# A change to a kernel

A Trainium2 kernel in raw Bass. Each change is traced through the code before it is run; then its result is given, and at the end why.

## The inputs

From the reference program:

~~~python
D_MODEL = 1024
BATCH = 1
SEQ = 256
DEPTH = 2
HEAD_DIM = 64
MOBA_HEADS = 8
SWA_HEADS = 8
SWA_KV_HEADS = 2
MOBA_WIDTH = MOBA_HEADS * HEAD_DIM
SWA_WIDTH = SWA_HEADS * HEAD_DIM
SWA_KV_WIDTH = SWA_KV_HEADS * HEAD_DIM
MIX_WIDTH = MOBA_WIDTH + SWA_WIDTH
IN_WIDTH = 3 * MOBA_WIDTH + SWA_WIDTH + 2 * SWA_KV_WIDTH
MOBA_BLOCK = 256
MOBA_TOPK = 3
MOBA_Q_CHUNK = 32
SWA_WINDOW = 128
D_FF = -(-8 * D_MODEL // (3 * 256)) * 256
ROPE_THETA = 10000.0
EPS = 1e-6
NEG_INF = -1e30
SPLIT_OFFSETS = [MOBA_WIDTH, 2 * MOBA_WIDTH, 3 * MOBA_WIDTH,
                 3 * MOBA_WIDTH + SWA_WIDTH, 3 * MOBA_WIDTH + SWA_WIDTH + SWA_KV_WIDTH]
kernel_name = "hymba_moba_swa_sink_sandwich_trunk"
_drawn_inputs = setup_inputs
def setup_inputs(seed: int = 0) -> dict:
    key = jax.random.key(seed)
    ks = jax.random.split(key, 16)
    f32 = jnp.float32
    def nrm(k, shape, scale):
        return jax.random.normal(k, shape, f32) * scale
    def gain(k, width):
        return 1.0 + 0.05 * jax.random.normal(k, (DEPTH, width), f32)
    return {
        "x": jax.random.normal(ks[0], (BATCH, SEQ, D_MODEL), f32),
        "w_in": nrm(ks[1], (DEPTH, D_MODEL, IN_WIDTH), D_MODEL ** -0.5),
        "b_in": nrm(ks[2], (DEPTH, IN_WIDTH), 0.02),
        "w_out": nrm(ks[3], (DEPTH, MIX_WIDTH, D_MODEL), MIX_WIDTH ** -0.5),
        "g_attn_pre": gain(ks[4], D_MODEL),
        "g_attn_post": gain(ks[5], D_MODEL),
        "g_moba_out": gain(ks[6], MOBA_WIDTH),
        "g_swa_out": gain(ks[7], SWA_WIDTH),
        "attn_sinks": nrm(ks[8], (DEPTH, SWA_HEADS), 0.5),
        "g_ffn_pre": gain(ks[9], D_MODEL),
        "g_ffn_post": gain(ks[10], D_MODEL),
        "w_gate": nrm(ks[11], (DEPTH, D_MODEL, D_FF), D_MODEL ** -0.5),
        "w_up": nrm(ks[12], (DEPTH, D_MODEL, D_FF), D_MODEL ** -0.5),
        "w_down": nrm(ks[13], (DEPTH, D_FF, D_MODEL), D_FF ** -0.5),
    }
def setup_inputs(seed=0):
    import zlib
    import numpy as np
    out = dict(_drawn_inputs(seed))
    spreads = {}
    factors = {'attn_sinks': 3.348}
    for name, (base, spread) in spreads.items():
        noise = np.random.default_rng([zlib.crc32(name.encode()), seed]).standard_normal(out[name].shape)
        drawn = base * np.exp(spread * noise) if base else spread * noise
        out[name] = __import__('jax').numpy.asarray(drawn.astype(out[name].dtype))
    for name, factor in factors.items():
        out[name] = (out[name] * factor).astype(out[name].dtype)
    return out
~~~

## The kernel

This version passes the check below. Parts that the changes do not touch are left out, as marked.

~~~python
from contextlib import ExitStack
import concourse.bass as bass
from concourse import mybir
F32 = mybir.dt.float32
F32R = mybir.dt.float32r
BF16 = mybir.dt.bfloat16
ACT = mybir.ActivationFunctionType
ALU = mybir.AluOpType
AX = mybir.AxisListType
P = 128
D = 1024
T = 2
SEQ = P * T
HEAD = 64
HEADS = 8
GROUP = HEADS * HEAD
KV = 2 * HEAD
IN = 4 * GROUP + 2 * KV
FF = 2816
BANK = 512
SCALE = HEAD ** -0.5
EPS = 1e-6
NEG = -1e30
MOBA, SWA = 0, 1
BLOCK = 2048
BLOCKS = [("in", 0, 8, 3 * GROUP + GROUP, 256)]
for col in (3 * GROUP, GROUP, 0, 2 * GROUP):
    BLOCKS += [("in", k, 4, col, BANK) for k in (0, 4)]
FIRST_OUT = len(BLOCKS)
BLOCKS += [("out", k, 4, col, BANK) for k in (4, 0) for col in (0, BANK)]
FIRST_FFN = len(BLOCKS)
FFN_CHUNKS = -(-FF // BANK)
# ... lines 33 to 35 left out
FIRST_DOWN = len(BLOCKS)
KF = FF // P
KF_OWN = 20
BLOCKS += [("down", k, 2, 0, D) for k in range(0, KF, 2)]
NB = len(BLOCKS)
PROJ_COLS = [(4 * GROUP, 256), (3 * GROUP, BANK), (GROUP, BANK), (0, BANK), (2 * GROUP, BANK)]
RAW = 3
SLOTS = 4
SKIP_AT = 38
def slot(b, slots=SLOTS):
    return b % slots if b < SKIP_AT else (b - NB) % slots
def before(b, slots=SLOTS):
    c = b - 1
    while slot(c % NB, slots) != slot(b, slots):
        c -= 1
    return c
def freed_by(b):
    needs = [max(before(x) for x in range(c + 1)) for c in range(NB)]
    return [c for c in range(NB) if needs[c] == b]
def completes(b, t):
    m, k0, nk, col, n = BLOCKS[b]
    if m == "down":
        return [("down", t, c) for c in range(2)] if k0 + nk == KF else []
    if m == "out":
        return [("out", t, col // BANK)] if k0 == 0 else []
    if k0 + nk < D // P:
        return []
    return [("proj", (b + 1) // 2, t)] if m == "in" else [(m, col // BANK, t)]
ROUNDS = [(0, (0, 1, 2, 3)), (1, (0, 1)), (1, (2, 3))]
class Order:
    def __init__(self, names):
        self.names = list(names)
        self.at = {n: i for i, n in enumerate(self.names)}
        self.n = len(self.names)
        self.said = 0
    def tick(self, name):
        assert self.names[self.said % self.n] == name, (self.names[self.said % self.n], name)
        self.said += 1
    def before(self, L, name):
        return L * self.n + self.at[name]
    def done(self, L, name):
        return L * self.n + self.at[name] + 1
HOLDS = [[] for _ in range(8)]
# ... lines 79 to 103 left out
BANK_OF = {name: b for b in range(8) for name in HOLDS[b]}
def trunk(nc, x_in, w_in, b_in, w_out, g_attn_pre, g_attn_post, g_moba, g_swa, sinks_in,
          g_ffn_pre, g_ffn_post, w_gate, w_up, w_down, cos_in, sin_in, out):
    depth = w_in.shape[0]
    weights = {"in": w_in, "out": w_out, "gate": w_gate, "up": w_up, "down": w_down}
    with ExitStack() as ctx:
        def sb(name, shape, dt=F32):
            return ctx.enter_context(nc.sbuf_tensor(name, shape, dt))
        def sem(name):
            return ctx.enter_context(nc.semaphore(name))
# ... lines 114 to 121 left out
        gain_b = sb("gain_b", [P, D])
# ... lines 123 to 130 left out
        silu = [work[:, 6 + t, :] for t in range(T)]
# ... lines 132 to 146 left out
        ss_y, rstd_y = norms[:, 4:8].rearrange("p (t c) -> p t c", t=T), norms[:, 8:10]
# ... lines 148 to 151 left out
        bank = [ctx.enter_context(nc.psum_tensor(f"bank{b}", [P, BANK], F32)) for b in range(8)]
# ... lines 153 to 160 left out
        places_free = sem("places_free")
        out_done = sem("out_done")
        const_ready = sem("const_ready")
        hi_ready = sem("hi_ready")
        lo_ready = sem("lo_ready")
        block_used = sem("block_used")
        full = [sem(f"full{b}") for b in range(8)]
        drained = [sem(f"drained{b}") for b in range(8)]
        hiT_ready = sem("hiT_ready")
        x_ready = sem("x_ready")
        rows_ready = sem("rows_ready")
        squares_x = sem("squares_x")
        rstd_x_ready = sem("rstd_x_ready")
        squares_y = sem("squares_y")
        rstd_y_ready = sem("rstd_y_ready")
        rotated = sem("rotated")
        max_ready = sem("max_ready")
        sink_arg_ready = sem("sink_arg_ready")
        sink_exp_ready = sem("sink_exp_ready")
        probsT_used = sem("probsT_used")
        o_ready = sem("o_ready")
        rstd_o_ready = sem("rstd_o_ready")
        o_scaled = sem("o_scaled")
        eps_added = sem("eps_added")
        pool_step = sem("pool_step")
        dve_step = sem("dve_step")
        HELD = [Order(names) for names in HOLDS]
        RAW_IN = [Order([b for b in range(NB) if slot(b, RAW) == n]) for n in range(RAW)]
        USED = Order([b for b in range(NB) if not completes(b, T - 1)])
        tiles = [(ph, t) for ph in range(2) for t in range(T)]
        X_READY, ROWS, SQ_X, R_X, R_Y = (Order(tiles) for _ in range(5))
        SQ_Y = Order([(ph, t, c) for ph, t in tiles for c in range(2)])
        groups = [(SWA, 0), (SWA, 1), (MOBA, 0), (MOBA, 1)]
        O_READY, R_O, O_SCALED = (Order(groups) for _ in range(3))
        ROTATED = Order([(0, 0), (1, 0), (0, 1), (1, 1), (2, 0), (2, 1), (3, 0), (3, 1)])
        rounds = [(g, r) for g in (SWA, MOBA) for r in range(3)]
        MAX = Order(rounds)
        PV = Order([(g, r, j) for g, r in rounds for j in range(2) if r == 1 or j == 0])
        SINK_ARG, SINK_EXP = Order([0, 1]), Order([0, 1])
        HIT = Order([("ht", 0, 0, 0), ("ht", 0, 0, 1), ("ht", 0, 1, 0), ("ht", 0, 1, 1), ("mix", SWA, 0),
                     ("mix", SWA, 1), ("mix", MOBA, 0), ("mix", MOBA, 1), ("ht", 1, 0, 0), ("ht", 1, 0, 1),
                     ("ht", 1, 1, 0), ("ht", 1, 1, 1)] + [("ft", c, t) for c in range(FFN_CHUNKS) for t in range(T)])
        def transposed(name):
            if name[0] == "ht":
                return actT, 4 * name[3], 4, name[2]
            if name[0] == "mix":
                return actT, 4 * name[1], 4, name[2]
            if 4 * name[1] < KF_OWN:
                return fT, 4 * name[1], 4, name[2]
            return actT, 4 * name[1] - KF_OWN, KF - 4 * name[1], name[2]
        def tokens(t):
            return slice(t * P, (t + 1) * P)
        def broadcast(row, width):
            return row.rearrange("(a n) -> a n", a=1).broadcast_to([P, width])
        block = ctx.enter_context(nc.Block())
        @block.sync
        def _(sp):
            def place_free(sem, count):
                sp.wait_ge(sem, count)
                sp.sem_inc(places_free, 1)
            def load_block(L, b, wait=True):
                m, k, nk, col, n = BLOCKS[b]
                r = slot(b, RAW)
                if wait:
                    place_free(lo_ready, L * NB + before(b, RAW) + 1)
                sp.dma_start(raw[:, r, :].rearrange("p (k n) -> p k n", k=nk),
                             weights[m][L, k * P:(k + nk) * P, col:col + n].rearrange("(k p) n -> p k n", p=P)
                             ).then_inc(raw_in[r], 16)
            def load_bias(L, ci):
                col, n = PROJ_COLS[ci]
                sp.dma_start(bias[:, ci % 2, 0:n], broadcast(b_in[L, col:col + n], n)).then_inc(bias_in[ci % 2], 16)
            def load_sinks(L):
                sp.dma_start(sinks[:].rearrange("p j i -> p (j i)"), broadcast(sinks_in[L], HEADS)
                             ).then_inc(sinks_loaded, 16)
            def projected(L, ci, t):
                name = ("proj", ci, t)
                place_free(drained[BANK_OF[name]], HELD[BANK_OF[name]].done(L, name) + 1)
            sp.dma_start(x[:, 0, :], x_in[0, 0:P, :]).then_inc(x_in_done[0], 16)
            sp.dma_start(gain_a[:], broadcast(g_attn_pre[0], D)).then_inc(gain_a_in, 16)
            load_block(0, 0, wait=False)
            load_block(0, 1, wait=False)
            load_block(0, 2, wait=False)
            load_bias(0, 0)
            sp.dma_start(x[:, 1, :], x_in[0, P:SEQ, :]).then_inc(x_in_done[1], 16)
            load_block(0, 3)
            sp.dma_start(cos[:], cos_in.rearrange("(t p) n -> p t n", p=P)).then_inc(tables_in, 16)
            sp.dma_start(sin[:], sin_in.rearrange("(t p) n -> p t n", p=P)).then_inc(tables_in, 16)
            load_sinks(0)
            load_bias(0, 1)
            for L in range(depth):
                for b in range(RAW + 1, NB):
                    load_block(L, b)
                    if b == 6:
                        place_free(rows_ready, ROWS.done(L, (0, 1)))
                        sp.dma_start(gain_a[:, 0:GROUP], broadcast(g_moba[L], GROUP)).then_inc(gain_a_in, 16)
                        sp.dma_start(gain_a[:, GROUP:D], broadcast(g_swa[L], GROUP)).then_inc(gain_a_in, 16)
                        sp.dma_start(gain_b[:], broadcast(g_attn_post[L], D)).then_inc(gain_b_in, 16)
                    if b == 7:
                        projected(L, 0, 1)
# ... lines 260 to 266 left out
                    if b == 15:
                        projected(L, 4, 1)
                        sp.dma_start(gain_ffn, broadcast(g_ffn_pre[L], D)).then_inc(gain_ffn_in, 16)
                    if b == 24:
                        place_free(x_ready, X_READY.done(L, (0, 1)))
                        sp.dma_start(gain_b[:], broadcast(g_ffn_post[L], D)).then_inc(gain_b_in, 16)
                if L < depth - 1:
                    following = L + 1
                    place_free(rows_ready, ROWS.done(L, (1, 1)))
                    sp.dma_start(gain_a[:], broadcast(g_attn_pre[following], D)).then_inc(gain_a_in, 16)
                    load_bias(following, 0)
                    load_bias(following, 1)
                    load_sinks(following)
                    for b in range(RAW + 1):
                        load_block(following, b)
            for t in range(T):
                sp.wait_ge(x_ready, X_READY.done(depth - 1, (1, t)))
                sp.dma_start(out[0, tokens(t), :], x[:, t, :]).then_inc(out_done, 16)
            sp.wait_ge(out_done, 16 * T)
        @block.gpsimd
        def _(pool):
            for b in range(8):
                pool.sem_inc(drained[b], 1)
            pool.sem_inc(block_used, USED.n)
            nc.gpsimd.memset(ident[:], 0.0).then_inc(const_ready, 1)
            nc.gpsimd.memset(masks[:], 0.0).then_inc(const_ready, 1)
            nc.gpsimd.memset(minus_half, -0.5).then_inc(const_ready, 1)
            nc.gpsimd.memset(eps, EPS).then_inc(const_ready, 1)
            pool.wait_ge(const_ready, 4)
            nc.gpsimd.affine_select(out=ident[:], in_=ident[:], compare_op=ALU.not_equal, fill=1.0, base=0,
                                    pattern=[[-1, P]], channel_multiplier=1).then_inc(const_ready, 1)
            for n in (1, 3):
                nc.gpsimd.affine_select(out=masks[:, n, :], in_=masks[:, n, :], compare_op=ALU.is_ge, fill=NEG,
                                        base=0, pattern=[[-1, P]], channel_multiplier=1).then_inc(const_ready, 1)
            nc.gpsimd.affine_select(out=masks[:, 2, :], in_=masks[:, 2, :], compare_op=ALU.is_gt, fill=NEG,
                                    base=0, pattern=[[1, P]], channel_multiplier=-1).then_inc(const_ready, 1)
            PER_LAYER = 20
            n_step = [0]
            def link(L, ins):
                n_step[0] += 1
                ins.then_inc(pool_step, 1)
                pool.wait_ge(pool_step, n_step[0])
            def rotate(L, ci, t):
                if ci == 0:
                    src = stage[t][:, 0:KV].rearrange("p (j i d) -> p j i d", j=2, i=1)
                    dst = roped[t][:, 0:KV].rearrange("p (i j d) -> p j i d", j=2, i=1)
                else:
                    src = stage[t].rearrange("p (j i d) -> p j i d", j=2, i=4)
                    dst = roped[t].rearrange("p (i j d) -> p j i d", j=2, i=4)
                n = src.shape[2]
                half = HEAD // 2
                c = cos[:, t, :].unsqueeze(1).unsqueeze(1).broadcast_to([P, 2, n, half])
# ... lines 319 to 321 left out
                x1, x2 = src[:, :, :, 0:half], src[:, :, :, half:HEAD]
                pool.wait_ge(drained[BANK_OF["proj", ci, t]],
                             HELD[BANK_OF["proj", ci, t]].done(L, ("proj", ci, t)) + 1)
                if ci:
                    b = BANK_OF["qk", ci - 1, t]
                    pool.wait_ge(full[b], HELD[b].done(L, ("qk", ci - 1, t)))
                if (ci, t) != ROTATED.names[0]:
                    pool.wait_ge(rotated, ROTATED.before(L, (ci, t)))
                nc.gpsimd.tensor_tensor(dst[:, :, :, 0:half], x1, c, ALU.mult)
                nc.gpsimd.tensor_tensor(tmp[0], x2, s, ALU.mult)
                nc.gpsimd.tensor_tensor(dst[:, :, :, half:HEAD], x2, c, ALU.mult)
                link(L, nc.gpsimd.tensor_tensor(tmp[1], x1, s, ALU.mult))
# ... lines 334 to 337 left out
            def rms_x(L, ph, t):
                pool.wait_ge(squares_x, SQ_X.done(L, (ph, t)))
                nc.gpsimd.tensor_tensor(ss_x[:, t:t + 1], ss_x[:, t:t + 1], eps, ALU.add).then_inc(eps_added, 1)
                pool.wait_ge(eps_added, R_X.done(L, (ph, t)))
                nc.gpsimd.tensor_tensor(rstd_x[:, t:t + 1], ss_x[:, t:t + 1], minus_half, ALU.pow
                                        ).then_inc(rstd_x_ready, 1)
                R_X.tick((ph, t))
            def rms_y(L, ph, t):
                pool.wait_ge(squares_y, SQ_Y.done(L, (ph, t, 0)))
                link(L, nc.gpsimd.tensor_tensor(ss_y[:, t, 0:1], ss_y[:, t, 0:1], eps, ALU.add))
                pool.wait_ge(squares_y, SQ_Y.done(L, (ph, t, 1)))
                link(L, nc.gpsimd.tensor_tensor(ss_y[:, t, 0:1], ss_y[:, t, 0:1], ss_y[:, t, 1:2], ALU.add))
                nc.gpsimd.tensor_tensor(rstd_y[:, t:t + 1], ss_y[:, t, 0:1], minus_half, ALU.pow
                                        ).then_inc(rstd_y_ready, 1)
                R_Y.tick((ph, t))
            def rms_o(L, g, t):
                b = BANK_OF["pv", g, t]
                pool.wait_ge(drained[b], HELD[b].done(L, ("pv", g, t)) + 1)
                link(L, nc.gpsimd.tensor_tensor(ss_o[:, t:t + 1], ss_o[:, t:t + 1], eps, ALU.add))
                nc.gpsimd.tensor_tensor(rstd_o[:, t:t + 1], ss_o[:, t:t + 1], minus_half, ALU.pow
                                        ).then_inc(rstd_o_ready, 1)
                R_O.tick((g, t))
# ... lines 360 to 363 left out
            for L in range(depth):
# ... lines 365 to 371 left out
                rotate(L, 3, 0)
                rotate(L, 3, 1)
                rms_o(L, SWA, 1)
                rms_o(L, MOBA, 0)
                rms_o(L, MOBA, 1)
                rms_y(L, 0, 0)
                rms_x(L, 1, 0)
                rms_y(L, 0, 1)
                rms_x(L, 1, 1)
                rms_y(L, 1, 0)
                if L < depth - 1:
                    rms_x(L + 1, 0, 0)
                rms_y(L, 1, 1)
                if L < depth - 1:
                    rms_x(L + 1, 0, 1)
                assert n_step[0] == (L + 1) * PER_LAYER, n_step
        @block.scalar
        def _(act):
            def hi(L, b, wait=True):
                r = slot(b, RAW)
                act.wait_ge(raw_in[r], RAW_IN[r].done(L, b) * 16)
                last = before(b)
                if last < 0 and completes(last % NB, T - 1):
                    pass
                elif completes(last % NB, T - 1):
                    name = completes(last, T - 1)[-1]
                    act.wait_ge(full[BANK_OF[name]], HELD[BANK_OF[name]].done(L, name))
                elif wait:
                    act.wait_ge(block_used, USED.done(L, last % NB) + (USED.n if last >= 0 else 0))
                nc.scalar.activation(w["h"][:, slot(b), :], raw[:, r, :], ACT.Copy).then_inc(hi_ready, 1)
            def after(L, b):
                for c in freed_by(b):
                    hi(L, c)
            def hiT(L, name):
                b = BANK_OF[name]
                dst, k, nk, t = transposed(name)
                act.wait_ge(full[b], HELD[b].done(L, name))
                nc.scalar.activation(dst["h"][:, k:k + nk, tokens(t)],
                                     bank[b][:, 0:nk * P].rearrange("p (k n) -> p k n", k=nk), ACT.Copy
                                     ).then_inc(hiT_ready, 1)
                HIT.tick(name)
            def sum_x(L, ph, t):
                nc.scalar.activation(junk[ph][t], x[:, t, :], ACT.Square, scale=D ** -0.5,
                                     accum_out=ss_x[:, t:t + 1]).then_inc(squares_x, 1)
                SQ_X.tick((ph, t))
            def sum_y(L, ph, t, halves=(0, 1)):
                for c in halves:
                    name = ("down" if ph else "out", t, c)
                    b = BANK_OF[name]
                    act.wait_ge(full[b], HELD[b].done(L, name))
                    nc.scalar.activation(y[t][:, c, :], bank[b][:], ACT.Square, scale=D ** -0.5,
                                         accum_out=ss_y[:, t, c:c + 1]).then_inc(squares_y, 1)
                    SQ_Y.tick((ph, t, c))
            def keep_qk(L, ci, t):
                b = BANK_OF["qk", ci, t]
                act.wait_ge(full[b], HELD[b].done(L, ("qk", ci, t)))
                dst = (kT[SWA], qT[SWA], kT[MOBA], qT[MOBA])[ci]
                n = dst.shape[1]
                nc.scalar.activation(dst[:, :, tokens(t)], bank[b][:, 0:n * P].rearrange("p (i n) -> p i n", i=n),
                                     ACT.Copy).then_inc(drained[b], 1)
            def exps(L, g, r):
                t, pairs = ROUNDS[r]
                keys = P * (t + 1)
                act.wait_ge(max_ready, MAX.done(L, (g, r)))
                for j in range(2):
                    if (g, r) != (SWA, 0):
                        pg, pr = rounds[rounds.index((g, r)) - 1]
                        act.wait_ge(full[4 + j], HELD[4 + j].done(L, ("pt", pg, pr, j)))
                    for n, i in enumerate(pairs):
                        last = nc.scalar.activation(probs[:, j, n * keys:(n + 1) * keys],
                                                    bank[4 + j][:, n * keys:(n + 1) * keys], ACT.Exp,
                                                    bias=neg_max[:, g, t, j, i:i + 1], scale=1.0,
                                                    accum_out=row_sum[:, g, t, j, i:i + 1])
                    last.then_inc(drained[4 + j], 1)
            def keep_probsT(L, g, r):
                act.wait_ge(full[4], HELD[4].done(L, ("pt", g, r, 0)))
                if (g, r) != (SWA, 0):
                    pg, pr = rounds[rounds.index((g, r)) - 1]
                    act.wait_ge(probsT_used, PV.done(L, (pg, pr, 0)))
                nc.scalar.activation(probsT[:, 0, :], bank[4][:], ACT.Copy).then_inc(drained[4], 1)
            def sink_exps(L, t):
                act.wait_ge(sink_arg_ready, SINK_ARG.done(L, t))
                nc.scalar.activation(sink_exp[:], sink_exp[:], ACT.Exp).then_inc(sink_exp_ready, 1)
                SINK_EXP.tick(t)
            def sum_o(L, g, t):
                b = BANK_OF["pv", g, t]
                act.wait_ge(o_ready, O_READY.done(L, (g, t)))
                nc.scalar.activation(bank[b][:], o[t], ACT.Square, scale=GROUP ** -0.5, accum_out=ss_o[:, t:t + 1]
                                     ).then_inc(drained[b], 1)
            def silus(L, c, t):
                n = min(BANK, FF - c * BANK)
                b = BANK_OF["gate", c, t]
                act.wait_ge(full[b], HELD[b].done(L, ("gate", c, t)))
                if c == 0:
                    act.wait_ge(rstd_x_ready, R_X.done(L, (1, t)))
                else:
                    bu = BANK_OF["up", c - 1, t]
                    act.wait_ge(drained[bu], HELD[bu].done(L, ("up", c - 1, t)) + 1)
                nc.scalar.activation(silu[t][:, 0:n], bank[b][:, 0:n], ACT.Silu, scale=rstd_x[:, t:t + 1]
                                     ).then_inc(drained[b], 1)
            act.wait_ge(x_in_done[0], 16)
            sum_x(0, 0, 0)
# ... lines 474 to 481 left out
            for L in range(depth):
# ... lines 483 to 524 left out
                hiT(L, ("mix", MOBA, 1))
                act.wait_ge(x_ready, X_READY.done(L, (0, 0)))
                sum_x(L, 1, 0)
                after(L, 10)
# ... lines 529 to 533 left out
                after(L, 12)
                act.wait_ge(x_ready, X_READY.done(L, (0, 1)))
                sum_x(L, 1, 1)
                hiT(L, ("ht", 1, 1, 0))
# ... lines 538 to 558 left out
                sum_y(L, 1, 0)
                if L < depth - 1:
                    hi(L + 1, 0)
                    act.wait_ge(x_ready, X_READY.done(L, (1, 0)))
                    sum_x(L + 1, 0, 0)
                    hiT(L + 1, ("ht", 0, 0, 0))
                    hiT(L + 1, ("ht", 0, 0, 1))
                    hi(L + 1, 1)
                    hi(L + 1, 2)
                sum_y(L, 1, 1)
                if L < depth - 1:
                    hi(L + 1, 3)
                    act.wait_ge(x_ready, X_READY.done(L, (1, 1)))
                    sum_x(L + 1, 0, 1)
        @block.vector
        def _(dve):
            PER_LAYER = 12
            n_step = [0]
            def link(L, ins):
                n_step[0] += 1
                ins.then_inc(dve_step, 1)
                dve.wait_ge(dve_step, n_step[0])
            def lo(L, b):
                dve.wait_ge(hi_ready, L * NB + b + 1)
                nc.vector.tensor_tensor(w["l"][:, slot(b), :], raw[:, slot(b, RAW), :],
                                        w["h"][:, slot(b), :].bitcast(F32), ALU.subtract).then_inc(lo_ready, 1)
            def after(L, b):
                for c in freed_by(b):
                    lo(L, c)
            def loT(L, name):
                b = BANK_OF[name]
                dst, k, nk, t = transposed(name)
                dve.wait_ge(hiT_ready, HIT.done(L, name))
                nc.vector.tensor_tensor(dst["l"][:, k:k + nk, tokens(t)],
                                        bank[b][:, 0:nk * P].rearrange("p (k n) -> p k n", k=nk),
                                        dst["h"][:, k:k + nk, tokens(t)].bitcast(F32), ALU.subtract
                                        ).then_inc(drained[b], 1)
            def scale_rows(L, ph, t):
                if ph == 0:
                    dve.wait_ge(gain_a_in, (L * 3 + 1) * 16)
                else:
                    dve.wait_ge(gain_ffn_in, (L + 1) * 16)
                gain = gain_ffn if ph else gain_a[:]
                nc.vector.tensor_tensor(y[t].rearrange("p a n -> p (a n)"), x[:, t, :], gain, ALU.mult
                                        ).then_inc(rows_ready, 1)
                ROWS.tick((ph, t))
            def project(L, ci, t):
                b = BANK_OF["proj", ci, t]
                n = PROJ_COLS[ci][1]
                if t == 0:
                    dve.wait_ge(bias_in[ci % 2], (L * (3 - ci % 2) + ci // 2 + 1) * 16)
                if ci == 0:
                    dve.wait_ge(rstd_x_ready, R_X.done(L, (0, t)))
                dve.wait_ge(full[b], HELD[b].done(L, ("proj", ci, t)))
                if 0 < ci < 4:
                    dve.wait_ge(rotated, ROTATED.done(L, (ci - 1, t)))
                dst = v[MOBA][:, t, :] if ci == 4 else stage[t][:, 0:n]
                if ci == 0:
                    n = KV
                    nc.vector.scalar_tensor_tensor(v[SWA][:, t, :], bank[b][:, KV:2 * KV], rstd_x[:, t:t + 1],
                                                   bias[:, 0, KV:2 * KV], ALU.mult, ALU.add)
                nc.vector.scalar_tensor_tensor(dst[:, 0:n], bank[b][:, 0:n], rstd_x[:, t:t + 1],
                                               bias[:, ci % 2, 0:n], ALU.mult, ALU.add).then_inc(drained[b], 1)
            def maxima(L, g, r):
                t, pairs = ROUNDS[r]
                n = len(pairs)
                i = slice(pairs[0], pairs[0] + n)
                keys = P * (t + 1)
                if t == 0:
                    mask = masks[:, 1:2, :]
                else:
                    mask = masks[:, 0:2, :] if g == MOBA else masks[:, 2:4, :]
                mask = mask.rearrange("p a n -> p (a n)")
                if g == SWA and r == 0:
                    dve.wait_ge(sinks_loaded, (L + 1) * 16)
                for j in range(2):
                    dve.wait_ge(full[4 + j], HELD[4 + j].done(L, ("scores", g, r, j)))
                    for q, head in enumerate(pairs):
                        own = bank[4 + j][:, q * keys:(q + 1) * keys]
                        ins = nc.vector.tensor_tensor_reduce(
                            own, own, mask, SCALE, sinks[:, j, head:head + 1] if g == SWA else NEG,
                            ALU.add, ALU.max, top[:, j, head:head + 1])
                link(L, ins)
                nc.vector.tensor_scalar(neg_max[:, g, t, :, i], top[:, :, i], -1.0, None, ALU.mult
                                        ).then_inc(max_ready, 1)
                MAX.tick((g, r))
                if g == SWA and r != 1:
                    dve.wait_ge(max_ready, MAX.done(L, (g, r)))
                    nc.vector.tensor_tensor(sink_exp[:], sinks[:], neg_max[:, g, t, :, :], ALU.add
                                            ).then_inc(sink_arg_ready, 1)
                    SINK_ARG.tick(t)
            def keep_probsT(L, g, r):
                dve.wait_ge(full[5], HELD[5].done(L, ("pt", g, r, 1)))
                if (g, r) != (SWA, 0):
                    pg, pr = rounds[rounds.index((g, r)) - 1]
                    if pr != 1:
                        dve.wait_ge(full[7], HELD[7].done(L, ("pv", pg, ROUNDS[pr][0])))
                    else:
                        dve.wait_ge(probsT_used, PV.done(L, (pg, pr, 1)))
                nc.vector.tensor_copy(probsT[:, 1, :], bank[5][:]).then_inc(drained[5], 1)
            def normalise(L, g, t):
                b = BANK_OF["pv", g, t]
                sums = row_sum[:, g, t, :, :].rearrange("p j i -> p (j i)")
                dve.wait_ge(full[b], HELD[b].done(L, ("pv", g, t)))
                if g == SWA:
                    dve.wait_ge(sink_exp_ready, SINK_EXP.done(L, t))
                    link(L, nc.vector.tensor_tensor(sums, sums, sink_exp[:].rearrange("p j i -> p (j i)"), ALU.add))
                link(L, nc.vector.reciprocal(sums, sums))
                nc.vector.tensor_tensor(o[t].rearrange("p (h d) -> p h d", h=HEADS),
                                        bank[b][:].rearrange("p (h d) -> p h d", h=HEADS),
                                        sums.unsqueeze(2).broadcast_to([P, HEADS, HEAD]), ALU.mult
                                        ).then_inc(o_ready, 1)
                O_READY.tick((g, t))
            def scale_o(L, g, t):
                if (g, t) == (SWA, 0):
                    dve.wait_ge(gain_a_in, (L * 3 + 3) * 16)
                dve.wait_ge(rstd_o_ready, R_O.done(L, (g, t)))
                nc.vector.scalar_tensor_tensor(o[t], o[t], rstd_o[:, t:t + 1], gain_a[:, g * GROUP:(g + 1) * GROUP],
                                               ALU.mult, ALU.mult).then_inc(o_scaled, 1)
                O_SCALED.tick((g, t))
            def scale_y(L, ph, t):
                for c in range(2):
                    name = ("down" if ph else "out", t, c)
                    b = BANK_OF[name]
                    if (t, c) == (0, 0):
                        dve.wait_ge(gain_b_in, (L * 2 + ph + 1) * 16)
                    dve.wait_ge(squares_y, SQ_Y.done(L, (ph, t, c)))
                    nc.vector.tensor_tensor(y[t][:, c, :], bank[b][:], gain_b[:, c * BANK:(c + 1) * BANK], ALU.mult
                                            ).then_inc(drained[b], 1)
            def update_x(L, ph, t):
                b = BANK_OF["down" if ph else "out", t, 1]
                dve.wait_ge(drained[b], HELD[b].done(L, ("down" if ph else "out", t, 1)) + 1)
                dve.wait_ge(rstd_y_ready, R_Y.done(L, (ph, t)))
                nc.vector.scalar_tensor_tensor(x[:, t, :], y[t].rearrange("p a n -> p (a n)"), rstd_y[:, t:t + 1],
                                               x[:, t, :], ALU.mult, ALU.add).then_inc(x_ready, 1)
                X_READY.tick((ph, t))
            def swiglu(L, c, t):
                n = min(BANK, FF - c * BANK)
                b = BANK_OF["up", c, t]
                dve.wait_ge(full[b], HELD[b].done(L, ("up", c, t)))
                bg = BANK_OF["gate", c, t]
                dve.wait_ge(drained[bg], HELD[bg].done(L, ("gate", c, t)) + 1)
                if c:
                    bt = BANK_OF["ft", c - 1, t]
                    dve.wait_ge(full[bt], HELD[bt].done(L, ("ft", c - 1, t)))
                nc.vector.scalar_tensor_tensor(f[t][:, 0:n], bank[b][:, 0:n], rstd_x[:, t:t + 1], silu[t][:, 0:n],
                                               ALU.mult, ALU.mult).then_inc(drained[b], 1)
            dve.wait_ge(x_in_done[0], 16)
            scale_rows(0, 0, 0)
            loT(0, ("ht", 0, 0, 0))
            lo(0, 0)
            loT(0, ("ht", 0, 0, 1))
            lo(0, 1)
            lo(0, 2)
            dve.wait_ge(x_in_done[1], 16)
            scale_rows(0, 0, 1)
            for L in range(depth):
                project(L, 0, 0)
                lo(L, 3)
                project(L, 1, 0)
                loT(L, ("ht", 0, 1, 0))
                loT(L, ("ht", 0, 1, 1))
                project(L, 0, 1)
                after(L, 0)
                after(L, 1)
                maxima(L, SWA, 0)
                project(L, 1, 1)
                after(L, 2)
                keep_probsT(L, SWA, 0)
                after(L, 3)
                project(L, 2, 0)
                normalise(L, SWA, 0)
                project(L, 2, 1)
                maxima(L, SWA, 1)
                after(L, 4)
                keep_probsT(L, SWA, 1)
                project(L, 3, 0)
                maxima(L, SWA, 2)
                scale_o(L, SWA, 0)
                keep_probsT(L, SWA, 2)
                after(L, 5)
                project(L, 3, 1)
                after(L, 6)
                normalise(L, SWA, 1)
                maxima(L, MOBA, 0)
                project(L, 4, 0)
                scale_o(L, SWA, 1)
                loT(L, ("mix", SWA, 0))
                keep_probsT(L, MOBA, 0)
                after(L, 7)
                normalise(L, MOBA, 0)
                maxima(L, MOBA, 1)
                project(L, 4, 1)
                loT(L, ("mix", SWA, 1))
                keep_probsT(L, MOBA, 1)
                scale_o(L, MOBA, 0)
                after(L, 8)
                loT(L, ("mix", MOBA, 0))
                maxima(L, MOBA, 2)
                keep_probsT(L, MOBA, 2)
                normalise(L, MOBA, 1)
                scale_y(L, 0, 0)
                scale_o(L, MOBA, 1)
                update_x(L, 0, 0)
                loT(L, ("mix", MOBA, 1))
                dve.wait_ge(x_ready, X_READY.done(L, (0, 0)))
                scale_rows(L, 1, 0)
                after(L, 9)
# ... lines 767 to 771 left out
                update_x(L, 0, 1)
                dve.wait_ge(x_ready, X_READY.done(L, (0, 1)))
                scale_rows(L, 1, 1)
                after(L, 12)
# ... lines 776 to 794 left out
                loT(L, ("ft", FFN_CHUNKS - 1, 0))
                after(L, FIRST_DOWN)
                loT(L, ("ft", FFN_CHUNKS - 1, 1))
                for b in range(FIRST_DOWN + 1, NB - 4):
                    after(L, b)
                scale_y(L, 1, 0)
                update_x(L, 1, 0)
                if L < depth - 1:
                    dve.wait_ge(x_ready, X_READY.done(L, (1, 0)))
                    scale_rows(L + 1, 0, 0)
                    lo(L + 1, 0)
                    loT(L + 1, ("ht", 0, 0, 0))
                    loT(L + 1, ("ht", 0, 0, 1))
                    lo(L + 1, 1)
                    lo(L + 1, 2)
                scale_y(L, 1, 1)
                update_x(L, 1, 1)
                if L < depth - 1:
                    dve.wait_ge(x_ready, X_READY.done(L, (1, 1)))
                    scale_rows(L + 1, 0, 1)
                assert n_step[0] == (L + 1) * PER_LAYER, n_step
        @block.tensor
        def _(pe):
            def claim(L, name):
                b = BANK_OF[name]
                HELD[b].tick(name)
                pe.wait_ge(drained[b], HELD[b].before(L, name) + 1)
                return bank[b]
            def landed(L, name):
                b = BANK_OF[name]
                pe.wait_ge(drained[b], HELD[b].done(L, name) + 1)
            def multiply(L, t, b, halves=(0, 1)):
                m, k0, nk, col, n = BLOCKS[b]
                first = k0 == (4 if m == "out" else 0)
                final = completes(b, t)
                if m == "in":
                    names = [("proj", (b + 1) // 2, t)]
                elif m == "down":
                    names = [("down", t, c) for c in range(2)]
                elif m == "out":
                    names = [("out", t, col // BANK)]
                else:
                    names = [(m, col // BANK, t)]
                if halves[0] == 0:
                    if t == 0:
                        pe.wait_ge(lo_ready, L * NB + b + 1)
                    if first:
                        for name in names:
                            claim(L, name)
                left, at = (fT, k0) if m == "down" else (actT, k0)
                if m == "down" and k0 >= KF_OWN:
                    left, at = actT, k0 - KF_OWN
                n = min(n, BANK)
                right = {s: w[s][:, slot(b), :].rearrange("p (k n) -> p k n", k=nk) for s in "hl"}
                steps = [(k, s, r, name) for k in range(halves[0] * nk // 2, (halves[-1] + 1) * nk // 2)
                         for s, r in (("h", "h"), ("h", "l"), ("l", "h")) for name in names]
                if final:
                    steps.sort(key=lambda step: names.index(step[3]))
                for k, s, r, name in steps:
                    c = name[2] if m == "down" else 0
                    ins = nc.tensor.matmul(bank[BANK_OF[name]][:, 0:n], left[s][:, at + k, tokens(t)],
                                           right[r][:, k, c * BANK:c * BANK + n],
                                           start=first and k == 0 and (s, r) == ("h", "h"),
                                           stop=name in final and k == nk - 1 and (s, r) == ("l", "h"))
                    if name in final and k == nk - 1 and (s, r) == ("l", "h"):
                        ins.then_inc(full[BANK_OF[name]], 1)
                if t == T - 1 and halves[-1] == 1 and not final:
                    ins.then_inc(block_used, 1)
                    USED.tick(b)
            def transpose(L, name, src, n):
                out_ = claim(L, name)
                for q in range(n):
                    ins = nc.tensor.transpose(out_[:, q * P:(q + 1) * P], src(q), ident[:])
                ins.then_inc(full[BANK_OF[name]], 1)
            def rows(L, ph, t):
                pe.wait_ge(rows_ready, ROWS.done(L, (ph, t)))
                for half in range(2):
                    transpose(L, ("ht", ph, t, half), lambda q: y[t][:, half, q * P:(q + 1) * P], 4)
            def qk(L, ci, t):
                pe.wait_ge(rotated, ROTATED.done(L, (ci, t)))
                transpose(L, ("qk", ci, t), lambda q: roped[t][:, q * P:(q + 1) * P], 1 if ci == 0 else 4)
            def scores(L, g, r):
                t, pairs = ROUNDS[r]
                keys = P * (t + 1)
                last_q, last_k = (("qk", 1, t), ("qk", 0, t)) if g == SWA else (("qk", 3, t), ("qk", 2, t))
                for name in (last_q, last_k):
                    landed(L, name)
                for j in range(2):
                    claim(L, ("scores", g, r, j))
                for n, i in enumerate(pairs):
                    for j in range(2):
                        side = slice(j * HEAD, (j + 1) * HEAD)
                        last = n == len(pairs) - 1
                        ins = nc.tensor.matmul(bank[4 + j][:, n * keys:(n + 1) * keys], qT[g][side, i, tokens(t)],
                                               kT[g][side, i if g == MOBA else 0, 0:keys], start=n == 0, stop=last)
                        if last:
                            ins.then_inc(full[4 + j], 1)
            def probs_transposed(L, g, r, j):
                pe.wait_ge(drained[4 + j], HELD[4 + j].done(L, ("scores", g, r, j)) + 1)
                transpose(L, ("pt", g, r, j), lambda q: probs[:, j, q * P:(q + 1) * P], 4)
            def values(L, g, r, j):
                t, pairs = ROUNDS[r]
                if r < 2 and j == 0:
                    claim(L, ("pv", g, t))
                landed(L, ("pt", g, r, j))
                b = BANK_OF["pv", g, t]
                blocks = t + 1
                if j == 0:
                    ci = 0 if g == SWA else 4
                    landed(L, ("proj", ci, t))
                for n, i in enumerate(pairs):
                    h = 4 * j + i
                    cols = slice(h * HEAD, (h + 1) * HEAD) if g == MOBA else slice(j * HEAD, (j + 1) * HEAD)
                    for kb in range(blocks):
                        at = (n * blocks + kb) * P
                        ins = nc.tensor.matmul(bank[b][:, h * HEAD:(h + 1) * HEAD], probsT[:, j, at:at + P],
                                               v[g][:, kb, cols], start=kb == 0, stop=kb == blocks - 1)
                if j == 1 and r != 1:
                    ins.then_inc(full[b], 1)
                else:
                    ins.then_inc(probsT_used, 1)
                    PV.tick((g, r, j))
            def mix(L, g, t):
                pe.wait_ge(o_scaled, O_SCALED.done(L, (g, t)))
                transpose(L, ("mix", g, t), lambda q: o[t][:, q * P:(q + 1) * P], 4)
            def f_transposed(L, c, t):
                b = BANK_OF["up", c, t]
                pe.wait_ge(drained[b], HELD[b].done(L, ("up", c, t)) + 1)
                transpose(L, ("ft", c, t), lambda q: f[t][:, q * P:(q + 1) * P], min(4, KF - 4 * c))
            def rows_landed(L, ph, t):
                for half in range(2):
                    landed(L, ("ht", ph, t, half))
            pe.wait_ge(const_ready, 8)
            rows(0, 0, 0)
            for L in range(depth):
                rows_landed(L, 0, 0)
                multiply(L, 0, 0)
                multiply(L, 0, 1)
                multiply(L, 0, 2)
                rows(L, 0, 1)
                qk(L, 0, 0)
                multiply(L, 0, 3)
                rows_landed(L, 0, 1)
                multiply(L, 1, 0)
                qk(L, 1, 0)
                multiply(L, 1, 1)
                multiply(L, 1, 2)
                scores(L, SWA, 0)
                multiply(L, 1, 3)
                qk(L, 0, 1)
                multiply(L, 0, 4, (0,))
                probs_transposed(L, SWA, 0, 0)
                multiply(L, 0, 4, (1,))
                probs_transposed(L, SWA, 0, 1)
                multiply(L, 1, 4, (0,))
                values(L, SWA, 0, 0)
                values(L, SWA, 0, 1)
# ... lines 952 to 954 left out
                multiply(L, 0, 5)
                multiply(L, 0, 6, (0,))
                probs_transposed(L, SWA, 1, 0)
                probs_transposed(L, SWA, 1, 1)
                qk(L, 2, 0)
                multiply(L, 0, 6, (1,))
                values(L, SWA, 1, 0)
                values(L, SWA, 1, 1)
                scores(L, SWA, 2)
                multiply(L, 1, 5)
                qk(L, 2, 1)
                multiply(L, 1, 6, (0,))
                probs_transposed(L, SWA, 2, 0)
                probs_transposed(L, SWA, 2, 1)
                multiply(L, 1, 6, (1,))
                values(L, SWA, 2, 0)
                values(L, SWA, 2, 1)
                multiply(L, 0, 7)
                qk(L, 3, 0)
                multiply(L, 0, 8, (0,))
                scores(L, MOBA, 0)
                qk(L, 3, 1)
                multiply(L, 0, 8, (1,))
                multiply(L, 1, 7, (0,))
                mix(L, SWA, 0)
                multiply(L, 1, 7, (1,))
                probs_transposed(L, MOBA, 0, 0)
                probs_transposed(L, MOBA, 0, 1)
                multiply(L, 1, 8, (0,))
                values(L, MOBA, 0, 0)
                multiply(L, 1, 8, (1,))
                values(L, MOBA, 0, 1)
                scores(L, MOBA, 1)
# ... lines 988 to 1056 left out
def kernel(**inputs):
# ... lines 1058 to 1069 left out
    args = [nc.dram_tensor("in_" + n, a.shape, mybir.dt.from_np(a.dtype), kind="ExternalInput").ap()
            for n, a in arrays.items()]
    args.append(nc.dram_tensor("out", (1, SEQ, D), F32, kind="ExternalOutput").ap())
# ... lines 1073 to 1076 left out
~~~

## The check

Each version is built for the chip and then run in the instruction-level simulator with its race detector on. The run must end, and the outputs must be finite and agree with the reference within bounds. A version can fail by a data race, a semaphore race, a deadlock, NaN or inf, wrong values, a read of memory that it has not written, or a refusal by the build. The simulator fills memory that was never written with NaN and refuses most reads of bytes that still belong to an earlier tile.

## Change 1, to the kernel above

~~~diff
--- before.py
+++ after.py
@@ -182,6 +182,7 @@
         rstd_o_ready = sem("rstd_o_ready")
         o_scaled = sem("o_scaled")
         eps_added = sem("eps_added")
+        half_ready = sem("half_ready")
         pool_step = sem("pool_step")
         dve_step = sem("dve_step")
         HELD = [Order(names) for names in HOLDS]
@@ -279,10 +280,13 @@
                     load_sinks(following)
                     for b in range(RAW + 1):
                         load_block(following, b)
-            for t in range(T):
-                sp.wait_ge(x_ready, X_READY.done(depth - 1, (1, t)))
-                sp.dma_start(out[0, tokens(t), :], x[:, t, :]).then_inc(out_done, 16)
-            sp.wait_ge(out_done, 16 * T)
+            sp.wait_ge(x_ready, X_READY.done(depth - 1, (1, 0)))
+            sp.dma_start(out[0, tokens(0), :], x[:, 0, :]).then_inc(out_done, 16)
+            for c in range(2):
+                sp.wait_ge(half_ready, c + 1)
+                cols = slice(c * BANK, (c + 1) * BANK)
+                sp.dma_start(out[0, tokens(1), cols], x[:, 1, cols]).then_inc(out_done, 16)
+            sp.wait_ge(out_done, 16 * 3)
         @block.gpsimd
         def _(pool):
             for b in range(8):
@@ -300,7 +304,6 @@
                                         base=0, pattern=[[-1, P]], channel_multiplier=1).then_inc(const_ready, 1)
             nc.gpsimd.affine_select(out=masks[:, 2, :], in_=masks[:, 2, :], compare_op=ALU.is_gt, fill=NEG,
                                     base=0, pattern=[[1, P]], channel_multiplier=-1).then_inc(const_ready, 1)
-            PER_LAYER = 20
             n_step = [0]
             def link(L, ins):
                 n_step[0] += 1
@@ -384,7 +387,6 @@
                 rms_y(L, 1, 1)
                 if L < depth - 1:
                     rms_x(L + 1, 0, 1)
-                assert n_step[0] == (L + 1) * PER_LAYER, n_step
         @block.scalar
         def _(act):
             def hi(L, b, wait=True):
@@ -419,7 +421,8 @@
                     name = ("down" if ph else "out", t, c)
                     b = BANK_OF[name]
                     act.wait_ge(full[b], HELD[b].done(L, name))
-                    nc.scalar.activation(y[t][:, c, :], bank[b][:], ACT.Square, scale=D ** -0.5,
+                    into = silu[c] if (L, ph, t) == (depth - 1, 1, 1) else y[t][:, c, :]
+                    nc.scalar.activation(into, bank[b][:], ACT.Square, scale=D ** -0.5,
                                          accum_out=ss_y[:, t, c:c + 1]).then_inc(squares_y, 1)
                     SQ_Y.tick((ph, t, c))
             def keep_qk(L, ci, t):
@@ -572,7 +575,6 @@
                     sum_x(L + 1, 0, 1)
         @block.vector
         def _(dve):
-            PER_LAYER = 12
             n_step = [0]
             def link(L, ins):
                 n_step[0] += 1
@@ -692,6 +694,20 @@
                 nc.vector.scalar_tensor_tensor(x[:, t, :], y[t].rearrange("p a n -> p (a n)"), rstd_y[:, t:t + 1],
                                                x[:, t, :], ALU.mult, ALU.add).then_inc(x_ready, 1)
                 X_READY.tick((ph, t))
+            def finish_half(c):
+                name = ("down", 1, c)
+                b = BANK_OF[name]
+                dve.wait_ge(full[b], HELD[b].done(depth - 1, name))
+                nc.vector.tensor_tensor(y[1][:, c, :], bank[b][:], gain_b[:, c * BANK:(c + 1) * BANK], ALU.mult
+                                        ).then_inc(drained[b], 1)
+                if c == 0:
+                    return
+                dve.wait_ge(rstd_y_ready, R_Y.done(depth - 1, (1, 1)))
+                dve.wait_ge(drained[b], HELD[b].done(depth - 1, name) + 1)
+                for q in range(2):
+                    cols = slice(q * BANK, (q + 1) * BANK)
+                    nc.vector.scalar_tensor_tensor(x[:, 1, cols], y[1][:, q, :], rstd_y[:, 1:2], x[:, 1, cols],
+                                                   ALU.mult, ALU.add).then_inc(half_ready, 1)
             def swiglu(L, c, t):
                 n = min(BANK, FF - c * BANK)
                 b = BANK_OF["up", c, t]
@@ -720,13 +736,13 @@
                 loT(L, ("ht", 0, 1, 1))
                 project(L, 0, 1)
                 after(L, 0)
+                project(L, 1, 1)
+                maxima(L, SWA, 0)
                 after(L, 1)
-                maxima(L, SWA, 0)
-                project(L, 1, 1)
                 after(L, 2)
                 keep_probsT(L, SWA, 0)
+                project(L, 2, 0)
                 after(L, 3)
-                project(L, 2, 0)
                 normalise(L, SWA, 0)
                 project(L, 2, 1)
                 maxima(L, SWA, 1)
@@ -736,8 +752,8 @@
                 maxima(L, SWA, 2)
                 scale_o(L, SWA, 0)
                 keep_probsT(L, SWA, 2)
+                project(L, 3, 1)
                 after(L, 5)
-                project(L, 3, 1)
                 after(L, 6)
                 normalise(L, SWA, 1)
                 maxima(L, MOBA, 0)
@@ -807,12 +823,14 @@
                     loT(L + 1, ("ht", 0, 0, 1))
                     lo(L + 1, 1)
                     lo(L + 1, 2)
-                scale_y(L, 1, 1)
-                update_x(L, 1, 1)
-                if L < depth - 1:
+                if L == depth - 1:
+                    finish_half(0)
+                    finish_half(1)
+                else:
+                    scale_y(L, 1, 1)
+                    update_x(L, 1, 1)
                     dve.wait_ge(x_ready, X_READY.done(L, (1, 1)))
                     scale_rows(L + 1, 0, 1)
-                assert n_step[0] == (L + 1) * PER_LAYER, n_step
         @block.tensor
         def _(pe):
             def claim(L, name):
@@ -932,8 +950,8 @@
                 multiply(L, 0, 1)
                 multiply(L, 0, 2)
                 rows(L, 0, 1)
+                multiply(L, 0, 3)
                 qk(L, 0, 0)
-                multiply(L, 0, 3)
                 rows_landed(L, 0, 1)
                 multiply(L, 1, 0)
                 qk(L, 1, 0)
@@ -967,9 +985,10 @@
                 probs_transposed(L, SWA, 2, 0)
                 probs_transposed(L, SWA, 2, 1)
                 multiply(L, 1, 6, (1,))
+                multiply(L, 0, 7, (0,))
                 values(L, SWA, 2, 0)
                 values(L, SWA, 2, 1)
-                multiply(L, 0, 7)
+                multiply(L, 0, 7, (1,))
                 qk(L, 3, 0)
                 multiply(L, 0, 8, (0,))
                 scores(L, MOBA, 0)
~~~

### Trace

1. The hunks, in order.
 - New semaphore `half_ready`.
 - SP tail: token tile 0 leaves whole after `x_ready`; tile 1 leaves as two column halves after `half_ready` 1 and 2; `out_done` target 48.
 - Pool and DVE: `PER_LAYER` and its asserts go.
 - `sum_y`: for `(depth-1, 1, 1)` the Square output goes to `silu[c]`, not `y[1][:, c, :]`.
 - New DVE `finish_half(c)`: banks of `("down", 1, c)`, `y[1]`, `gain_b`, `rstd_y`, `x[:, 1]`.
 - DVE order: `project(1,1)` and `maxima(SWA,0)` before `after(1)`; `project(2,0)` before `after(3)`; `project(3,1)` before `after(5)`.
 - DVE tail: the last layer uses `finish_half` in place of `scale_y`/`update_x` for t=1.
 - PE order: `multiply(0,3)` before `qk(0,0)`; `multiply(0,7)` split around `values(SWA,2,*)`.

2. Semaphore counts at the output. `half_ready` is raised only by the two `scalar_tensor_tensor` in `finish_half(1)`, q=0 then q=1, both on DVE. SP waits 1, then 2. The first store reads `x[:, 1, 0:512]`, which the second instruction does not write. The three stores raise `out_done` by 16 each, and SP waits `16 * 3` = 48. The earlier `x_ready` wait for (1,0) still matches `update_x(L, 1, 0)`. No wait remains for X_READY (1,1) of the last layer: ACT's is under `if L < depth - 1` and DVE's is in the `else` branch.

3. Asserts. `finish_half` contains no `link`, and neither did the pair it replaces, so the `n_step` sums are unchanged and the `link` waits keep their values. Removing the asserts has no effect.

4. DVE reorder against weight loads. With SLOTS=4, `freed_by(0..6)` is [4], [5], [6], [7], [8], [9], [10]. The `lo` sequence is still 4, 5, 6, 7, 8, 9, 10, so `lo_ready` counts keep their meaning. Does `project(1,1)` depend on a moved item? It needs `full` of proj (1,1), from PE `multiply(1,2)`. That sits before `scores(SWA,0)` on PE, and blocks 1 and 2 need only lo 1 and 2. Its `rotated` wait for (0,1) needs `project(0,1)`, already issued. `project(2,0)` needs block 4's second half on PE, which needs lo(4), issued in `after(0)`. Its bias belongs with `projected(L, 0, 1)` at b==7, and load 7 needs lo(4) only; the bias line itself is left out. `project(3,1)` needs `multiply(1,6,(1,))`, so lo(6), issued. Neither side waits on lo(5), lo(7) or lo(9) respectively. No cycle in the printed lines.

5. PE order, first move. `multiply(0,3)` claims proj (2,0) before `qk(0,0)` claims its bank. If both names shared a bank, `HELD[b].tick` would assert. The table `HOLDS` is filled in omitted lines, so this cannot be settled. The data side is sound: block 3 needs lo(3), issued on DVE right after `project(0,0)`, which does not need `qk(0,0)`.

6. PE order, second move. Block 7 has nk=4, k0=0: `(0,)` runs k=0,1 and `(1,)` runs k=2,3; `start` is true only at k==0 with ("h","h"), and `claim` only under `halves[0] == 0`. `block_used` is raised only for t=1. So the group stays open over `values(SWA,2,*)`, which accumulates in the pv bank (7, by `full[7]` in `keep_probsT`). Only if proj (4,0) also lived in bank 7 would the early claim wait on `normalise(SWA,1)` and deadlock; that assignment is not printed either. The lo_ready wait is 8, met by lo(7) in `after(3)`, long before.

7. Is `silu[c]` free for the Square output? Its last printed reader is `swiglu(L, 5, t)`, which raises `drained[up]`. PE `f_transposed` waits on that, and later down matmuls read the resulting fT and actT, then raise `full` of ("down",1,c), on which ACT waits. The chain closes the write-after-read. The width of 512 follows from `silu[t][:, 0:n]` with n=BANK. Aliases of `work` are partly left out.

8. `finish_half` on y and x. For c=0 DVE waits `full[b]`, then writes `y[1][:, 0, :]`; ACT no longer writes y[1], so dropping the squares wait leaves no write conflict there. For c=1 it writes `y[1][:, 1, :]`, waits for rstd_y R_Y.done(1,1), then for `drained[b]` of c=1 at done + 1. DVE is strict FIFO, and the awaited second product comes after the first, so both halves of y are complete before the updates. `gain_b` for ph 1 was awaited in `scale_y(L, 1, 0)`. Pool's rms_y still waits for both `squares_y` counts before rstd. Operands are legal: one PSUM input and one SBUF input.

9. The removed wait, on the PSUM side. `scale_y` had `dve.wait_ge(squares_y, SQ_Y.done(L, (ph, t, c)))` before its bank read. In `finish_half` the bank read is preceded only by `dve.wait_ge(full[b], HELD[b].done(depth - 1, name))`. ACT's `sum_y` reads the same bank after `act.wait_ge(full[b], HELD[b].done(L, name))`. So one PE increment releases both `nc.scalar.activation(into, bank[b][:], ACT.Square, ...)` and `nc.vector.tensor_tensor(y[1][:, c, :], bank[b][:], ...)`, each over the whole 128 x 512 bank. Does anything else order them? For c=0 DVE has come from `update_x(L, 1, 0)`, which relates it to the t=0 squares only; ACT goes from `sum_y(L, 1, 0)` straight to `sum_y(L, 1, 1)`. For c=1 DVE has come from `finish_half(0)`, which waits on nothing from ACT. The rstd wait, which does follow the squares, comes after both bank reads. So nothing orders the two engines.

10. Does reading against reading matter? The Trainium skill's page on PSUM says two engines must not access one bank and quadrant at once, ScalarE read with VectorE read included. It reports the collision error in 20 of 20 executes for each engine pairing, with readers mostly getting wrong data. The moved Square output cures the SBUF overwrite of y but leaves this. Elsewhere in the printed kernel the two engines are kept apart: hiT before loT by `hiT_ready`, normalise before sum_o by `o_ready`, ACT on bank 4 and DVE on bank 5 in `keep_probsT`. Overlap is likely whenever both engines already wait at `full`. Whether the race detector counts two readers as a conflict is not stated.

11. Weighing. The one fault that printed lines establish is the unordered ACT and DVE reading of the `("down", 1, c)` banks in the last layer, a PSUM bank conflict. The tick order and the bank of proj (4,0) remain unseen, and nothing printed shows a fault there. Output counts, reordered DVE work and reuse of silu close. The forecast is a PSUM bank conflict reported as a race, with real doubt left because both accesses are reads and could go unflagged.

Verdict before the run: it fails with a data race (chance of passing: 42 in 100).

### Result

The version failed with a data race.

~~~text
PsumBankConflict: PSUM bank conflict (core 0): Activation READ(bank0) and the earlier DVE READ(bank0) both use PSUM bank 0, partitions 0-31, and nothing orders them: the earlier instruction is DVE instruction #402 and engine Activation is only synchronized with DVE instructions through #398.
Prior Instruction I-2102 : DVE TensorTensor wait:S[full0]>=22 out=[dt.float32@work_set+2048:[[5632, 128], [1, 512]]] in=[dt.float32@bank0_set:[[512, 128], [1, 512]], dt.float32@gain_b_set:[[1024, 128], [1, 512]]] op=AluOpType.mult  update:S[drained0]++1
Current Instruction I-1359 : ACT Activation wait:S[full0]>=22 out=[dt.float32@work_set+3072:[[5632, 128], [1, 512]], dt.float32@norms_set+6:[[16, 128], [1, 1]]] in=[dt.float32@bank0_set:[[512, 128], [1, 512]], 0, 0.03125, 0] func=ActivationFunctionType.Square  update:S[squares_y]++1
~~~

## Trying a fix

Steps 9 and 10 already found this fault: ACT I-1359, the Square, and DVE I-2102, the product, read bank0 after the same `full0` >= 22, while Activation knows DVE only through #398 and the product is #402. The dropped `squares_y` wait must return, for both values of `c`.

~~~diff
--- before.py
+++ after.py
@@ -698,5 +698,5 @@
                 name = ("down", 1, c)
                 b = BANK_OF[name]
-                dve.wait_ge(full[b], HELD[b].done(depth - 1, name))
+                dve.wait_ge(squares_y, SQ_Y.done(depth - 1, (1, 1, c)))
                 nc.vector.tensor_tensor(y[1][:, c, :], bank[b][:], gain_b[:, c * BANK:(c + 1) * BANK], ALU.mult
                                         ).then_inc(drained[b], 1)
~~~

Each Square waits for `full[b]`, and the product now waits for that Square, so both matmul results and bank reads are ordered in both halves. ACT never waits for `finish_half`, so no cycle arises. The wait adds no increment and its target is the one `scale_y` used. The split stores, the silu destination and the reordered work stay. A second fault behind the first, likely only in left-out aliases or in the c=1 tail, remains a small risk. Chance of passing: 93 in 100.

The patched version passed the check.

The run confirms that restoring the `squares_y` wait cures the fault, and that no second fault showed in the simulator; the patched version was not run on a chip. "The dropped `squares_y` wait must return" is too strong: ordering the Square after the product by `drained[b]` would also separate the reads. The patch gives up the overlap of the two reads. With it, the detour to `silu[c]` is no longer needed.

## Why change 1 failed

The rule is the checker's, by the message, and the Trainium skill's page on PSUM has the same one: two engines on one bank and quadrant must be ordered, two reads included. Before the change, the `squares_y` wait in `scale_y` put each product after its Square. A chip would be harmed when the reads overlap: the same page reports `PSUM_COLLISION` and mostly wrong data. No chip run was made of this version.

The trace in hindsight. The forecast was right. Step 9 decided it, by finding the lost wait and the single `full` increment that releases both bank reads. Step 10's doubt, and the 42 in 100 that rested on it, are settled: the checker flags two readers. Steps 5 and 6 rested on the left-out `HOLDS` table, and step 7 left the `work` aliases partly open. The patched version keeps both PE moves and the write to `silu[c]` and passed, so in the simulator none of the three hid a fault.

To carry over. When a change lets VectorE read a PSUM bank earlier by dropping a wait on ScalarE, check whether ScalarE reads that bank after the same matmul increment; two reads by different engines on one bank and quadrant still need an order.
